# A change to a kernel

A Trainium2 kernel in Tile. Each change is traced through the code before it is run; then its result is given, and at the end why.

## The reference

~~~python
import math
import jax, jax.numpy as jnp
from jax import lax
import numpy as np
D_MODEL = 1024
BATCH = 1
SEQ = 512
DEPTH = 1
MEM_LEN = 256
EPS = 1e-6
S5_WIDTH = 512
S5_GROUP = 16
S5_GROUPS = S5_WIDTH // S5_GROUP
S5_STATE = 64
SGU_WIDTH = 1024
SGU_HEADS = 8
SGU_HEAD_DIM = SGU_WIDTH // SGU_HEADS
CHUNK = 128
XATTN_HEADS = 4
XATTN_HEAD_DIM = D_MODEL // XATTN_HEADS
D_FF = ((8 * D_MODEL // 3 + 255) // 256) * 256
OFF_U = S5_WIDTH
OFF_V = OFF_U + SGU_WIDTH
OFF_GA = OFF_V + SGU_WIDTH
OFF_GB = OFF_GA + D_MODEL
IN_COLS = OFF_GB + D_MODEL
kernel_name = "hybrid_s5_gmlp_gated_encoder"
def rms_norm(x, g):
    xf = x.astype(jnp.float32)
    y = xf * lax.rsqrt(jnp.mean(xf * xf, axis=-1, keepdims=True) + EPS)
    return (y * g.astype(jnp.float32)).astype(x.dtype)
def layer_norm(x, g, b):
    xf = x.astype(jnp.float32)
    mu = jnp.mean(xf, axis=-1, keepdims=True)
    xc = xf - mu
    y = xc * lax.rsqrt(jnp.mean(xc * xc, axis=-1, keepdims=True) + EPS)
    return (y * g.astype(jnp.float32) + b.astype(jnp.float32)).astype(x.dtype)
def _linear_recurrence(e1, e2):
    a1, b1 = e1
    a2, b2 = e2
    return a1 * a2, a2 * b1 + b2
def s5_scan(u, lam_re, lam_im, log_step, b_re, b_im, c_re, c_im, reverse):
    f32 = jnp.float32
    seq = u.shape[0]
    lam = lax.complex(lam_re.astype(f32), lam_im.astype(f32))
    step = jnp.exp(log_step.astype(f32))[:, None]
    lam_bar = jnp.exp(lam * step)
    b = lax.complex(b_re.astype(f32), b_im.astype(f32))
    b_bar = ((lam_bar - 1.0) / lam)[..., None] * b
    bu = jnp.einsum('gpc,lbgc->lbgp', b_bar, u.astype(jnp.complex64))
    a = jnp.broadcast_to(lam_bar[None, None], (seq, 1) + lam_bar.shape)
    _, states = lax.associative_scan(_linear_recurrence, (a, bu), axis=0, reverse=reverse)
    c = lax.complex(c_re.astype(f32), c_im.astype(f32))
    return jnp.einsum('gcp,lbgp->lbgc', c, states).real
def s5_branch(xa, lam_re, lam_im, log_step, b_re, b_im, c_re, c_im, d, w_glu):
    f32 = jnp.float32
    bsz, seq, _ = xa.shape
    u = xa.astype(f32).reshape(bsz, seq, S5_GROUPS, S5_GROUP).transpose(1, 0, 2, 3)
    y = d.astype(f32).reshape(S5_GROUPS, S5_GROUP) * u
    for direction, reverse in ((0, False), (1, True)):
        y = y + s5_scan(u, lam_re[direction], lam_im[direction], log_step[direction],
                        b_re[direction], b_im[direction], c_re[direction], c_im[direction],
                        reverse)
    y = jax.nn.gelu(y.transpose(1, 0, 2, 3).reshape(bsz, seq, S5_WIDTH))
    y = y * jax.nn.sigmoid(y @ w_glu.astype(f32))
    return y.astype(xa.dtype)
def sgu_branch(zu, zv, ln_g, ln_b, w_s, bias):
    bsz, seq, _ = zu.shape
    zu = jax.nn.gelu(zu)
    zv = layer_norm(jax.nn.gelu(zv), ln_g, ln_b)
    zv = zv.reshape(bsz, seq // CHUNK, CHUNK, SGU_HEADS, SGU_HEAD_DIM)
    sv = jnp.einsum('hts,bnshd->bnthd', w_s, zv) + bias.T[None, None, :, :, None]
    return zu * sv.reshape(bsz, seq, SGU_WIDTH)
def memory_cross_attention(hn, memn, w_q, w_k, w_v, w_o):
    bsz, seq, _ = hn.shape
    q = (hn @ w_q).reshape(bsz, seq, XATTN_HEADS, XATTN_HEAD_DIM)
    k = (memn @ w_k).reshape(bsz, MEM_LEN, XATTN_HEADS, XATTN_HEAD_DIM)
    v = (memn @ w_v).reshape(bsz, MEM_LEN, XATTN_HEADS, XATTN_HEAD_DIM)
    s = jnp.einsum('blhd,bmhd->bhlm', q, k).astype(jnp.float32) * (XATTN_HEAD_DIM ** -0.5)
    p = jax.nn.softmax(s, axis=-1).astype(v.dtype)
    o = jnp.einsum('bhlm,bmhd->blhd', p, v).reshape(bsz, seq, D_MODEL)
    return o @ w_o
def swiglu(hn, w_gate, w_up, w_down):
    return (jax.nn.silu(hn @ w_gate) * (hn @ w_up)) @ w_down
def setup_inputs(seed: int = 0) -> dict:
    key = jax.random.key(seed)
    ks = iter(jax.random.split(key, 40))
    f32 = jnp.float32
    def nrm(shape, scale):
        return jax.random.normal(next(ks), shape, f32) * scale
    def gain(shape):
        return 1.0 + nrm(shape, 0.02)
    L, G, P, C, H = DEPTH, S5_GROUPS, S5_STATE, S5_GROUP, SGU_HEADS
    n_idx = jnp.arange(P, dtype=f32)
    lam_re = -0.5 + nrm((L, 2, G, P), 0.01)
    lam_im = math.pi * n_idx + nrm((L, 2, G, P), 0.01)
    log_step = jax.random.uniform(next(ks), (L, 2, G), f32, math.log(1e-3), math.log(1e-1))
    return {
        "x": nrm((BATCH, SEQ, D_MODEL), 1.0),
        "mem": nrm((BATCH, MEM_LEN, D_MODEL), 1.0),
        "mix_norm_g": gain((L, D_MODEL)),
        "w_in": nrm((L, D_MODEL, IN_COLS), D_MODEL ** -0.5),
        "s5_lam_re": lam_re,
        "s5_lam_im": lam_im,
        "s5_log_step": log_step,
        "s5_b_re": nrm((L, 2, G, P, C), (2 * C) ** -0.5),
        "s5_b_im": nrm((L, 2, G, P, C), (2 * C) ** -0.5),
        "s5_c_re": nrm((L, 2, G, C, P), (2 * P) ** -0.5),
        "s5_c_im": nrm((L, 2, G, C, P), (2 * P) ** -0.5),
        "s5_d": nrm((L, S5_WIDTH), 1.0),
        "s5_w_glu": nrm((L, S5_WIDTH, S5_WIDTH), S5_WIDTH ** -0.5),
        "sgu_ln_g": gain((L, SGU_WIDTH)),
        "sgu_ln_b": nrm((L, SGU_WIDTH), 0.02),
        "sgu_w": nrm((L, H, CHUNK, CHUNK), 0.5 * CHUNK ** -0.5),
        "sgu_bias": 1.0 + nrm((L, H, CHUNK), 0.02),
        "w_proj_a": nrm((L, S5_WIDTH, D_MODEL), S5_WIDTH ** -0.5),
        "w_proj_b": nrm((L, SGU_WIDTH, D_MODEL), SGU_WIDTH ** -0.5),
        "w_out": nrm((L, D_MODEL, D_MODEL), D_MODEL ** -0.5),
        "xattn_norm_g": gain((L, D_MODEL)),
        "mem_norm_g": gain((D_MODEL,)),
        "w_q": nrm((L, D_MODEL, D_MODEL), D_MODEL ** -0.5),
        "w_k": nrm((L, D_MODEL, D_MODEL), D_MODEL ** -0.5),
        "w_v": nrm((L, D_MODEL, D_MODEL), D_MODEL ** -0.5),
        "w_xo": nrm((L, D_MODEL, D_MODEL), D_MODEL ** -0.5),
        "ffn_norm_g": gain((L, D_MODEL)),
        "w_gate": nrm((L, D_MODEL, D_FF), D_MODEL ** -0.5),
        "w_up": nrm((L, D_MODEL, D_FF), D_MODEL ** -0.5),
        "w_down": nrm((L, D_FF, D_MODEL), D_FF ** -0.5),
        "final_norm_g": gain((D_MODEL,)),
    }
def reference(x, mem, mix_norm_g, w_in, s5_lam_re, s5_lam_im, s5_log_step, s5_b_re, s5_b_im,
              s5_c_re, s5_c_im, s5_d, s5_w_glu, sgu_ln_g, sgu_ln_b, sgu_w, sgu_bias,
              w_proj_a, w_proj_b, w_out, xattn_norm_g, mem_norm_g, w_q, w_k, w_v, w_xo,
              ffn_norm_g, w_gate, w_up, w_down, final_norm_g):
    memn = rms_norm(mem, mem_norm_g)
    h = x
    for i in range(DEPTH):
        n = rms_norm(h, mix_norm_g[i])
        proj = n @ w_in[i]
        xa = proj[..., :OFF_U]
        zu = proj[..., OFF_U:OFF_V]
        zv = proj[..., OFF_V:OFF_GA]
        gate_a = jax.nn.sigmoid(proj[..., OFF_GA:OFF_GB])
        gate_b = jax.nn.sigmoid(proj[..., OFF_GB:])
        ya = s5_branch(xa, s5_lam_re[i], s5_lam_im[i], s5_log_step[i], s5_b_re[i], s5_b_im[i],
                       s5_c_re[i], s5_c_im[i], s5_d[i], s5_w_glu[i])
        yb = sgu_branch(zu, zv, sgu_ln_g[i], sgu_ln_b[i], sgu_w[i], sgu_bias[i])
        merged = gate_a * (ya @ w_proj_a[i]) + gate_b * (yb @ w_proj_b[i])
        h = h + merged @ w_out[i]
        h = h + memory_cross_attention(rms_norm(h, xattn_norm_g[i]), memn,
                                       w_q[i], w_k[i], w_v[i], w_xo[i])
        h = h + swiglu(rms_norm(h, ffn_norm_g[i]), w_gate[i], w_up[i], w_down[i])
    return rms_norm(h, final_norm_g)
_drawn_inputs = setup_inputs
def setup_inputs(seed=0):
    import zlib
    import numpy as np
    out = dict(_drawn_inputs(seed))
    spreads = {}
    factors = {'mix_norm_g': 4.973,
     's5_lam_re': 64.0,
     's5_lam_im': 27.456,
     's5_log_step': 27.8,
     's5_b_re': 38.816,
     's5_b_im': 38.68,
     's5_c_re': 38.816,
     's5_c_im': 38.144,
     'sgu_ln_g': 8.0,
     'sgu_ln_b': 8.0,
     'sgu_bias': 7.868,
     'xattn_norm_g': 8.0,
     'mem_norm_g': 8.0,
     'ffn_norm_g': 16.855,
     'final_norm_g': 7.673}
    for name, (base, spread) in spreads.items():
        noise = np.random.default_rng([zlib.crc32(name.encode()), seed]).standard_normal(out[name].shape)
        drawn = base * np.exp(spread * noise) if base else spread * noise
        out[name] = __import__('jax').numpy.asarray(drawn.astype(out[name].dtype))
    for name, factor in factors.items():
        out[name] = (out[name] * factor).astype(out[name].dtype)
    return out
~~~

## The kernel

This version passes the check below. Parts that the changes do not touch are left out, as marked.

~~~python
import math
from contextlib import ExitStack
import concourse.bass as bass
import concourse.tile as tile
from concourse import mybir
from concourse._compat import with_exitstack
from concourse.masks import make_identity
F32 = mybir.dt.float32
F32R = mybir.dt.float32r
AF = mybir.ActivationFunctionType
ALU = mybir.AluOpType
AX = mybir.AxisListType
PSUM = bass.MemoryType.PSUM
DRAM = bass.MemoryType.DRAM
P = 128
D = 1024
T = 512
NT = T // P
KD = D // P
M = 256
NM = M // P
# ... lines 22 to 24 left out
C = 16
# ... lines 26 to 36 left out
NCH = T // Q
# ... lines 38 to 45 left out
def hybrid_layer_kernel(
    ctx: ExitStack,
# ... lines 48 to 50 left out
    w_proj_a, w_proj_b, w_out, xattn_norm_g, mem_norm_g, w_q, w_k, w_v, w_xo,
    ffn_norm_g, w_gate, w_up, w_down, final_norm_g,
    out,
):
    nc = tc.nc
    x, mem, out = x[0], mem[0], out[0]
    w_in, w_glu, w_proj_a, w_proj_b, w_out = w_in[0], s5_w_glu[0], w_proj_a[0], w_proj_b[0], w_out[0]
    w_q, w_k, w_v, w_xo = w_q[0], w_k[0], w_v[0], w_xo[0]
    w_gate, w_up, w_down = w_gate[0], w_up[0], w_down[0]
    cp = ctx.enter_context(tc.tile_pool(name="const", bufs=1))
    wp = ctx.enter_context(tc.tile_pool(name="weights", bufs=3))
    sp = ctx.enter_context(tc.tile_pool(name="slots", bufs=1))
    np_ = ctx.enter_context(tc.tile_pool(name="norm", bufs=2))
    dp = ctx.enter_context(tc.tile_pool(name="scratch", bufs=1, space=DRAM))
    pm = ctx.enter_context(tc.tile_pool(name="pmain", bufs=5, space=PSUM))
    pa = ctx.enter_context(tc.tile_pool(name="paux", bufs=3, space=PSUM))
    def bank(name):
# ... lines 68 to 76 stand in the diff
        halved[0] = hi, lo
        return hi
    pinned, halved = [False], [None]
    in_order = tc.keep_in_program_order
    LOADS, SPLITS, FAR = 3, 2, 7
# ... lines 82 to 95 stand in the diff
        tc.add_manual_dep(ins.ins, first.ins.name, mybir.DependencyInfo(
            mybir.DependencyClass.NoSync, mybir.DependencyReason.DATA), reason="order of the casts")
    APART = (48, 112)
    def halves_at(t, k, n, off):
        return tuple(t[:, i * k * n + o:(i + 1) * k * n + o].rearrange("p (k n) -> p k n", k=k)
                     for i, o in enumerate(off))
    sums_pool = [None]
    def sums_place(i, k, n, off=(0, 0)):
        return halves_at(sums_pool[0].tile([P, 2 * k * n + 128], F32R, tag=f"s{i}", name=f"s{i}", bufs=1), k, n, off)
# ... lines 105 to 111 stand in the diff
            for i in range(0, k, k // parts):
                ins = nc.sync.dma_start(got["raw"][:, i:i + k // parts], block(w, kb + i, k // parts, c0, n))
# ... lines 114 to 127 stand in the diff
    stp, powers = [None], []
    scratch, begun_sums = [None], {}
    def plan_unit(w, c0, ordered=False, lazy=False, borrow=False):
        kh = KD // 2
        b = lambda i, j: block(w, i * kh, kh, c0 + 256 * j, 256)
        r = {}
        def fresh(nm):
            if borrow and nm == "b21":
                r[nm] = scratch[0].rearrange("p a (b c) -> p (a b) c", c=256)
                return r[nm]
            r[nm] = (wp if nm == "b11" else stp[0]).tile([P, kh, 256], F32, tag="raw" if nm == "b11" else nm,
                                                         name=nm, bufs=3 if nm == "b11" else 2)
            return r[nm]
        def plain(nm, src):
            def f():
                ins = nc.sync.dma_start(fresh(nm), src)
                if ordered:
                    in_order(ins)
            return f
        def onto(nm, src):
            def f():
                add = nc.gpsimd.dma_start(r[nm], src, accum_op=ALU.add)
                if ordered and len(powers) >= NT:
# ... lines 151 to 155 left out
        def make(nm, *then):
            def f():
                ops = halves(r[nm])
                if then and not lazy:
                    tt(*then)
                return ops
            return f
        def sixth():
            ops = make("t", "b11", "t", "b11", ALU.subtract)()
# ... lines 165 to 167 left out
        if lazy:
            for q, then in ((6, ("t", "t", "b22", ALU.add)), (7, ("b11", "t", "b11", ALU.subtract)),
                            (4, ("t", "t", "b21", ALU.add))):
                begun_sums[q] = lambda x=then: in_order(nc.vector.tensor_tensor(r[x[0]], r[x[1]], r[x[2]], x[3]))
        return {q: ((w, c0, q), loads, made) for q, loads, made in (
            (1, [(4, plain("b11", b(0, 0)))], make("b11")),
            (2, [(4, plain("b21", b(1, 0)))], make("b21")),
            (5, [(7, plain("t", b(0, 0))), (5, onto("t", b(0, 1))), (5, plain("b22", b(1, 1)))],
             make("t", "t", "t", "b22", ALU.add)),
            (6, [], sixth),
            (7, [], make("b11")),
            (4, [], make("t")),
            (3, [], make("b22")))}
    PSRC = {1: (0, 0), 2: (1, 0), 3: (1, 1)}
    def pair_block(w, i, j, n):
        return block(w, i * KD // 2, KD // 2, 512 * n + 256 * j, 256)
# ... lines 184 to 186 left out
    def plan_pair(w, sums, early):
        ahead, spare = (LOADS, 0) if early else (LOADS + 1, 2)
        for b, (q, n) in enumerate( ((1, 0), (5, 0), (2, 0), (6, 0), (1, 1), (7, 0), (2, 1), (4, 0)) + (
                ((6, 1), (3, 0)) if early else ((3, 0), (6, 1))) + ((7, 1), (5, 1), (4, 1), (3, 1))):
            got = {}
            def load(q=q, n=n, got=got, other=b % (3 + spare) > 2):
                got["raw"] = (xsp[0] if other else wp).tile([P, KD // 2, 256], F32, tag="xs" if other else "raw",
                                                           name="wraw", bufs=2 if other else 3)
                nc.sync.dma_start(got["raw"], pair_block(w, *PSRC[q], n) if q in PSRC else sums[q, n])
            plan.append(((w, 512 * n, q), [(ahead, load)], lambda got=got: halves(got.pop("raw"))))
    msum = {q: dp.tile([P, KD // 2, 256], F32, name=f"msum{q}") for q in (4, 5, 6, 7)}
    def mixed_block(i, j):
        return block((w_gate, w_up)[j], i * KD // 2, KD // 2, FS, 256)
    def plan_mixed():
        def entry(q, tag, ahead):
            got = {}
            def load():
                got["raw"] = (wp if tag == "raw" else stp[0]).tile([P, KD // 2, 256], F32, tag=tag, name="wraw",
                                                                   bufs=3 if tag == "raw" else 2)
                in_order(nc.sync.dma_start(got["raw"], mixed_block(*PSRC[q]) if q in PSRC else msum[q]))
            def make():
                ops = halves(got.pop("raw"), 1 if q == 1 else None)
                if q == 1:
                    behind(cast[0], xo_cast[0])
                return ops
            return (w_gate, FS, q), [(ahead, load)], make
        return {q: entry(q, tag, ahead) for q, tag, ahead in (
            (1, "raw", 4), (2, "b21", 4), (5, "t", 7), (6, "b22", 5), (7, "raw", 5), (4, "b21", 5), (3, "b22", 4))}
    def plan_units(units, down):
        made = [plan_mixed()] + [plan_unit(*u, ordered=i < 2, lazy=i == 0, borrow=i == 1) for i, u in enumerate(units[1:])]
        plan.extend(made[n][q] for n, q in LEAD)
        for i, m in list(enumerate(made))[2:]:
            nx = made[i + 1] if i + 1 < len(made) else {}
            between = [nx[1]] if nx else down[:1]
            plan.extend([m[5], m[6]] + between + [m[7], nx[2] if nx else down[1], m[4], m[3]])
        plan.extend(down[2:])
# ... lines 223 to 225 left out
    def down_block(i, jc, c):
        row, k = (4 * c + 2 * i, 2) if c < CHUNKS - 1 else (NF - 2 + i, 1)
        return block(w_down, row, k, 512 * (1 - jc), 512)
    def down_sum(q, c):
        return dsum[q][:, 2 * c:min(2 * c + 2, NF // 2), :]
    def plan_sums(places):
        jobs = []
        pairs = {5: ((0, 0), (0, 1)), 7: ((0, 1), (1, 1)), 6: (None, (1, 1)), 4: (None, (1, 0))}
        for w, sums, qs in ((w_proj_b, bsum, (5, 7, 6)), (w_q, qsum, (5,)), (w_proj_b, bsum, (4,)), (w_q, qsum, (7, 6, 4))):
            for q in qs:
                first, more = pairs[q]
                for n in range(2):
                    jobs.append((sums[q, n], sums[q + (-1 if q == 6 else 2), n] if first is None else
                                 pair_block(w, *first, n), pair_block(w, *more, n)))
        for q, i, jc, more in ((5, 0, 0, lambda c: down_block(0, 1, c)), (7, 0, 1, lambda c: down_block(1, 1, c)),
                               (6, 1, 1, lambda c: down_sum(5, c)), (4, 1, 0, lambda c: down_sum(6, c))):
            for c in range(CHUNKS):
                jobs.append((down_sum(q, c), down_block(i, jc, c), more(c)))
        for q in (5, 7, 6, 4):
            first, more = pairs[q]
            jobs.append((msum[q], msum[q + (-1 if q == 6 else 2)] if first is None else mixed_block(*first), mixed_block(*more)))
        assert len(jobs) == len(places)
# ... lines 248 to 253 stand in the diff
                got = {}
                def load(q=q, c=c, got=got):
                    src = down_block(*DSRC[q], c) if q in DSRC else down_sum(q, c)
                    got["raw"] = wp.tile([P, 2, 512], F32, tag="raw", name="wraw", bufs=3)[:, :src.shape[1]]
                    nc.sync.dma_start(got["raw"], src)
                def make(q=q, c=c, got=got):
                    make_tokens(q, c)
                    return halves(got.pop("raw"))
                entries.append(((w, q, c), [(LOADS, load)], make))
    plan_tok(w_in, OFF_V, KD, parts=2)
    for c0 in range(0, SW, 256):
        plan_feat(w_in, c0, KD)
    plan_tok(w_in, OFF_V + 512, KD)
    first_copy = len(plan)
    for c0 in range(0, D, 256):
        plan_feat(w_in, OFF_GA + c0, KD)
    for c0 in range(0, GW, 256):
        plan_feat(w_in, OFF_U + c0, KD)
    for c0 in range(0, D, 256):
        plan_feat(w_in, OFF_GB + c0, KD)
    plan_pair(w_proj_b, bsum, True)
    for c0 in range(0, SW, 256):
# ... lines 276 to 285 stand in the diff
    plan_tok(w_xo, 0, KD)
    xo_cast = []
    for i in range(4):
        plan_block(w_xo, 2 * i, 2, 512, 512, place=(None, None, 2, 4)[i], ordered=True,
                   then=xo_cast.append if i == 1 else None)
    FS = 2560
    UNITS = [(w_gate, FS)] + [(w, c0) for c0 in range(0, FS, 512) for w in (w_gate, w_up)]
    LEAD = ((0, 1), (1, 1), (0, 2), (2, 1), (1, 2), (2, 2), (0, 5), (1, 5), (0, 6), (1, 6), (0, 7), (1, 7), (0, 4), (0, 3),
            (1, 4), (1, 3))
    down_tokens, down_plan = [], []
# ... lines 296 to 304 stand in the diff
        used_w[0] += 1
        assert len(plan[i][0]) == len(key) and plan[i][0][1:] == key[1:] and plan[i][0][0] is key[0]
        for j in range(i, min(i + FAR + 1, len(plan))):
            begin(j, i)
            if j - 1 >= len(tiles) and j - 1 <= i + SPLITS:
                split_w(j - 1)
        for j in range(len(tiles), min(i + SPLITS + 1, len(plan))):
            split_w(j)
        tile_, tiles[i] = tiles[i], None
        return tile_
    def begin(j, i):
        loads = plan[j][1]
        while loads and j - loads[0][0] <= i:
            loads.pop(0)[1]()
    def load_raw(j):
        begin(j, j)
    def split_w(j):
        tiles.append(plan[j][2]())
    def little(a, b):
        return nc.tensor.matmul(aux("idle")[0:16, 0:16], a[:, 0:16], b[:, 0:16], start=True, stop=True)
    def mm3(ps, a, b, start, stop, free=False, turn=False, parted=False):
        for i, (x, y) in enumerate(((0, 0), (0, 1), (1, 0))):
            m = nc.tensor.matmul(ps, a[x], b[y], start=start and i == 0, stop=stop and i == 2, skip_group_check=free)
            if turn:
                in_order(m)
            if parted and i < 2:
                if i:
                    behind(m, idle)
                else:
                    idle = little(a[0], b[0])
                    behind(idle, m)
    def feat(w, c0, act, nk, evac, n=T, kpt=4, parts=1, ps=None, part=None):
        if part is not None:
            for kb in range(0, nk, kpt):
                feat_block(ps, (kb,) + next_w(w, kb, kpt, c0, 256), act, nk, kpt, part[0], not part[1])
                tick(2.6)
# ... lines 341 to 344 left out
        ps = ps or [bank("pf0"), bank("pf1")]
        ws = []
        for kb in range(0, nk, kpt):
            ws.append((kb,) + next_w(w, kb, kpt, c0, 256))
            if parts == 1:
                feat_block(ps, ws.pop(), act, nk, kpt, slice(0, n))
                tick(5.2 * n / T)
        for i in range(parts if parts > 1 else 0):
            for x in ws:
                feat_block(ps, x, act, nk, kpt, slice(i * n // parts, (i + 1) * n // parts))
            tick(5.2 * len(ws) / parts)
        for j in range(2):
            evac(c0 // P + j, j, ps[j][:, :n])
    def feat_block(ps, x, act, nk, kpt, tsl, fresh=True):
        kb, hi, lo = x
        for j in range(2):
            cs = slice(j * P, (j + 1) * P)
            for k in range(kpt):
                kk = kb + k
                mm3(ps[j][:, tsl], (hi[:, k, cs], lo[:, k, cs]), (act[0][:, kk, tsl], act[1][:, kk, tsl]),
                    kk == 0 and fresh, kk == nk - 1, not fresh)
    RATE = 0.8
    def tokm(w, c0, act, nk, evac, ntok=NT, last=2, kpt=2, cut=None, t0=0, parted=False):
        toks = range(t0, t0 + ntok)
        ps = {t: bank(f"pt{t - t0}") for t in toks}
        nw = nk // kpt
        held = []
        full = slice(0, 512)
        for wi in range(nw):
            hi, lo = next_w(w, wi * kpt, kpt, c0, 512)
            held.append((wi, hi, lo))
            if wi < nw - last:
                todo, held = held, []
                for t in toks:
                    end = cut is not None and t == ntok - 1 and wi == nw - last - 1
                    tok_block(ps[t], t, todo, act, kpt, full, wi == 0, end)
                    if end:
                        cut(None, ps[t])
                tick(1.3 * ntok)
        for t in toks:
            if cut is not None and t == ntok - 1:
                for i in range(2):
                    p = aux("pcut", (P, 256))
                    tok_block(p, t, held, act, kpt, slice(256 * i, 256 * i + 256), True, True)
                    cut(i, p)
            else:
                tok_block(ps[t], t, held, act, kpt, full, nw == last, True, parted=parted and t == toks[-1])
                evac(t, ps[t])
            tick(1.3 * len(held))
    def tok_block(ps, t, ws, act, kpt, cs, first, final, turn=False, parted=False):
        tsl = slice(t * P, (t + 1) * P)
        for i, (wi, hi, lo) in enumerate(ws):
            for k in range(kpt):
                kk = wi * kpt + k
# ... lines 399 to 411 left out
    def tick(us=5.2):
        side["now"] += us / 5.2
        run_due()
        side["credit"] = min(side["credit"] + us * side["rate"], us)
        while side["credit"] > 0.0 and side["gen"] is not None:
            try:
                used = next(side["gen"])
            except StopIteration:
                side["gen"] = None
                return
            if used is None:
                side["credit"] = 0.0
                return
            side["credit"] -= used
    def gain(src, name, late=False):
# ... lines 427 to 437 left out
    def sum_sq(dst, src, sq=None, bias=0.0):
        if sq is None:
            sq = np_.tile([P, 512], F32, tag="ev", name="sq", bufs=2)
        act = nc.scalar.activation(sq[:, :src.shape[-1]], src, AF.Square, bias=bias, accum_out=dst)
        if pinned[0]:
            in_order(act)
# ... lines 444 to 451 left out
    HALF = (slice(0, 512), slice(512, 1024))
# ... lines 453 to 457 left out
    def rms_scale(src, g, dst, ss=None):
# ... lines 459 to 461 left out
    def turn_halves(src, part=(0, 1)):
# ... lines 463 to 469 left out
    def to_feat(src, hi, lo, tsl, full=None, skip=None, part=(0, 1), copied=False):
# ... lines 471 to 480 left out
    xsp = [None]
    def norm_feat(src, g, hi, lo, tsl, ss=None, full=None, skip=None):
        xs = xsp[0].tile([P, D], F32, tag="xs", name="xs", bufs=2)
# ... lines 484 to 486 left out
    NEAR, AWAY = {"A": 0, "B": 0, "C": 16, "D": 0, "E": 16}, {"A": 48, "B": 48, "C": 0, "D": 48, "E": 0}
    def slot(tag, shape, dt, name, place=NEAR):
        n = math.prod(shape[1:])
        t = sp.tile([P, KD * T + ROOM[tag]], dt, tag=tag, name=name)[:, place[tag]:place[tag] + n]
        return t.rearrange("p (a b c) -> p a b c", a=shape[1], b=shape[2]) if len(shape) == 4 else (
            t.rearrange("p (a b) -> p a b", a=shape[1]))
    def token_slot(name, place=NEAR):
        return tuple(slot(tag, (P, KD, T), F32R, name, place) for tag in "BC")
# ... lines 495 to 518 left out
    first_w = {i: [wp.tile([P, 2, 512], F32R, tag=n, name=f"w{n}", bufs=3) for n in ("hi", "lo")] for i in range(3)}
    def first_products(t, w, k):
        ts = slice(t * P, (t + 1) * P)
        kk = 2 * w + k
        hi, lo = first_w[w]
        mm3(pt[t], (xn_hi[:, kk, ts], xn_lo[:, kk, ts]), (hi[:, k], lo[:, k]), kk == 0, False, turn=pinned[0])
    def first_rows():
        sums, roots, facs, turned = {}, {}, {}, {}
        raw = [plan[i][3].pop("raw") for i in range(3)]
# ... lines 528 to 542 left out
        def sc(t, q):
            xs = xt[:, t, HALF[q]]
# ... lines 545 to 552 left out
        def hi(t, q):
            in_order(nc.scalar.copy(feat_part(xn_hi, t, q), turned[t, q]))
        def lo(t, q):
# ... lines 556 to 571 left out
        for step in ORDER.split():
# ... lines 573 to 588 left out
    def s5_setup():
# ... lines 590 to 600 left out
        for i, src in enumerate((s5_lam_re, s5_lam_im)):
            nc.sync.dma_start(lrows[G * i:G * i + G], src[0].rearrange("d g p -> g d p"))
        ps = aux("plam", (P, 2, G))
# ... lines 604 to 608 left out
        for c0 in range(0, C, C // 2):
# ... lines 610 to 614 left out
        for i, src in enumerate((s5_c_re, s5_c_im)):
# ... lines 616 to 635 left out
        a, rho, th, n, sn, hs, cs = (small() for _ in range(7))
# ... lines 637 to 645 left out
        A_.activation(hs, th, AF.Sin, scale=0.5)
# ... lines 647 to 649 left out
        t0, t1 = small(), small()
# ... lines 651 to 670 left out
        for src in (pr, pi):
# ... lines 672 to 981 left out
        xa = np_.tile([P, Q, NCH], F32, tag="ev", name="xa", bufs=2)
        nc.scalar.copy(xa, ps.rearrange("p (n l) -> p l n", l=Q)[:, ::-1, :])
        nc.sync.dma_start(ud[m * P:(m + 1) * P], xa)
    for c0 in range(0, SW, 256):
# ... lines 986 to 991 left out
    def layer_norm(t):
        nm, ss, ms, r = (np_.tile([P, 1 + (k == "ss")], F32, tag=k, name=k, bufs=2) for k in ("nm", "ss", "ms", "r"))
# ... lines 994 to 1031 left out
    gad = dp.tile([KD, P, T], F32, name="gad")
    def ga_evac(m, j, ps):
        z = np_.tile([P, T], F32, tag="ev", name="gas", bufs=2)
# ... lines 1035 to 1042 left out
    for c0 in range(OFF_GA, OFF_GB, 256):
# ... lines 1044 to 1047 left out
        ps = bank("psv")
# ... lines 1049 to 1057 left out
    K0, K1, T0, T1 = slice(0, 4), slice(4, 8), slice(0, 256), slice(256, 512)
    zf = []
    def zu_evac(m, j, ps):
        h = m - OFF_U // P
        if h < 4:
            if j == 0:
                zf.append(np_.tile([P, 2, T], F32, tag="gain", name="zf", bufs=2))
            z, ts = zf[-1][:, j, :], T0
        else:
            z, ts = np_.tile([P, T], F32, tag="ev", name="zu", bufs=2), slice(0, T)
# ... lines 1068 to 1074 left out
        t = np_.tile([P, 2, 256], F32, tag="ev", name="s3", bufs=2)
        nc.vector.tensor_tensor(t, zf[i][:, :, T0], zf[i][:, :, T1], ALU.subtract)
        split(yb_hi[:, k, T1], yb_lo[:, k, T1], t)
    for c0 in range(OFF_U, OFF_V, 256):
        feat(w_in, c0, xn, KD, zu_evac)
    def product(ps, u, q, start, ops):
        hi, lo = next_w(u[0], u[1], q)
# ... lines 1082 to 1099 left out
        t = np_.tile([P, 2, 256], F32, tag="ev", name=name, bufs=2)
        nc.scalar.copy(t, x)
        return t
    def minus(x, t):
        nc.vector.tensor_tensor(t, x, t, ALU.subtract)
        return t
    part = slot("A", (P, KD, T), F32, "part")
    def gb_evac(m, j, ps):
        in_order(nc.scalar.activation(part[:, m - OFF_GB // P, :], ps, AF.Sigmoid))
    bops = {q: (yb_hi[:, ks, ts], yb_lo[:, ks, ts])
            for q, ks, ts in ((1, K0, T0), (2, K1, T0), (7, K0, T1), (4, K1, T1))}
    def pair_sum(i):
        lw = slice(2 * i + 4, 2 * i + 6)
        z0, z1 = zf[i][:, :, T0], zf[i][:, :, T1]
        for yb_ in yb:
            nc.vector.tensor_tensor(z1, z1, yb_[:, lw, T1].bitcast(F32), ALU.subtract)
        nc.vector.tensor_tensor(z0, z1, z0, ALU.subtract)
    def last_sum(i):
        k, lw, z0 = slice(2 * i, 2 * i + 2), slice(2 * i + 4, 2 * i + 6), zf[i][:, :, T0]
        for yb_ in yb:
            nc.vector.tensor_tensor(z0, z0, yb_[:, lw, T0].bitcast(F32), ALU.add)
        split(bops[3][0][:, k], bops[3][1][:, k], z0)
    for i in range(2):
        later(1 + 1.5 * i, lambda i=i: pair_sum(i))
    for c0 in range(0, D, 256):
        feat(w_in, OFF_GB + c0, xn, KD, gb_evac)
    s12 = slot("C", (P, 4, 4, 256), F32R, "s12", AWAY)
    s4 = slot("B", (P, 2, 4, 256), F32R, "s4", AWAY)
    bops[5], bops[6], bops[3] = (s12[:, 0], s12[:, 1]), (s12[:, 2], s12[:, 3]), (s4[:, 0], s4[:, 1])
    for q, ts in ((5, T1), (6, T0)):
        for i in range(2):
            k = slice(2 * i, 2 * i + 2)
            split(bops[q][0][:, k], bops[q][1][:, k], zf[i][:, :, ts])
    def gated(n, f, ts, src):
        dst = part[:, 4 * n + 2 * f:4 * n + 2 * f + 2, ts]
# ... lines 1135 to 1142 left out
    gated(0, 0, T0, bv)
# ... lines 1144 to 1147 left out
    b_product(x1, 1, 1, True)
    v1 = seed(x1)
    store_outputs(1)
    for i in range(2):
        last_sum(i)
    b_product(bx, 0, 7)
    u3 = kept(bx, "u3")
    b_product(v1, 1, 2)
    store_outputs(1)
    gated(1, 0, T0, v1)
    gated(0, 1, T1, minus(bq, u3))
    b_product(bx, 0, 4)
    gated(0, 0, T1, bx)
    b_product(x1, 1, 6)
    u1 = zf[0][:, :, T0]
    nc.scalar.copy(u1, x1)
# ... lines 1164 to 1175 stand in the diff
    gated(0, 1, T0, minus(bq, u2))
    b_product(x1, 1, 7)
    u3 = kept(x1, "u3")
    for m in range(4):
        in_order(nc.scalar.copy(yg_hi[:, m, :], ygt[:, m, :]))
        nc.vector.tensor_tensor(yg_lo[:, m, :], ygt[:, m, :], yg_hi[:, m, :].bitcast(F32), ALU.subtract)
    bq = unit_bank("bq")
    b_product(bq, 1, 5, True)
    gated(1, 1, T1, minus(bq, u3))
    b_product(x1, 1, 4)
# ... lines 1186 to 1193 stand in the diff
        nc.vector.tensor_tensor(z2.rearrange("p n l -> p l n"), ps.rearrange("p (l n) -> p l n", l=Q),
                                ygt[:, m, :].rearrange("p (l n) -> p l n", l=Q), ALU.mult)
        split(ya_hi[:, m, :], ya_lo[:, m, :], z2.rearrange("p n l -> p (n l)"))
# ... lines 1197 to 1226 stand in the diff
        nc.sync.dma_start(mt, mem[t * P:(t + 1) * P, :])
        later(0.5, lambda: mem_scale(t, mt))
    def mem_scale(t, mt):
        rms_scale(mt, g_mem, mt)
# ... lines 1231 to 1239 stand in the diff
            nc.vector.tensor_tensor(h[:, t, HALF[half]], h[:, t, HALF[half]], ps, ALU.add)
            sum_sq(hss[:, layer, t, half:half + 1], h[:, t, HALF[half]])
            if half == 1:
                fin(t, hss[:, layer, t, :])
            elif fin0 is not None:
                fin0(t)
        return f
# ... lines 1247 to 1255 stand in the diff
    vts = []
    def k_evac(m, j, ps):
        split(kt_hi[:, m, :], kt_lo[:, m, :], ps)
    def v_evac(half):
        def f(t, ps):
            if not vts:
                vt = ap_.tile([P, 2, NM, D], F32R, tag="vt", name="vt", bufs=1)
                vts.extend((vt[:, 0], vt[:, 1]))
            vt_hi, vt_lo = vts
            cs = slice(half * 512, half * 512 + 512)
            split(vt_hi[:, t, cs], vt_lo[:, t, cs], ps)
        return f
    hops = {q: (hn_hi[:, ks, ts], hn_lo[:, ks, ts])
            for q, ks, ts in ((1, K0, T0), (2, K1, T0), (7, K0, T1), (4, K1, T1))}
    sd, se = (sp.tile([P, KD * T + ROOM[tag]], F32R, tag=tag, name="hs" + tag.lower()) for tag in "DE")
    part_at = lambda t, i: t[:, i:i + 1024].rearrange("p (k n) -> p k n", k=4)
    hops[6], hops[5] = halves_at(sd, 4, 256, APART), halves_at(se, 4, 256, (0, 64))
    hops[3] = (part_at(sd, 2176 + APART[0]), part_at(se, 2048 + 64))
    def token_sums():
        h11, h12, h21, h22 = (hfull[:, k, t] for t in (T0, T1) for k in (K0, K1))
        for q, dst, x, y, op in ((5, h22, h21, h22, ALU.subtract), (7, h21, h11, h21, ALU.subtract),
                                 (6, h11, h22, h11, ALU.subtract), (3, h12, h12, h11, ALU.add)):
            nc.vector.tensor_tensor(dst, x, y, op)
            later(0.5 * len(sums), lambda q=q, dst=dst: split(*hops[q], dst))
            sums.append(q)
    sums = []
    later(2, token_sums)
    for c0 in range(0, D, 256):
        feat(w_k, c0, mn, KD, k_evac, n=M)
    for half in range(2):
        tokm(w_v, half * 512, mn, KD, v_evac(half), ntok=NM, parted=half == 1)
    qs = {}
    def query_part(hd, ts, src):
        if hd not in qs:
            qq = mq_tile("qq", 0).rearrange("p (h k t) -> p h k t", h=2, k=2)
            qs[hd] = (qq[:, 0], qq[:, 1])
        split(qs[hd][0][:, :, ts], qs[hd][1][:, :, ts], src)
    def scores(hd):
        q_hi, q_lo = qs.pop(hd)
        scale = XD ** -0.5
        prob = ap_.tile([P, NT, M], F32, tag="prob", name="prob", bufs=1) if hd % 2 == 0 else \
            np_.tile([P, NT, M], F32, tag="gain", name="prob", bufs=2)
        for i in range(2):
            ps = bank("psc").rearrange("p (t m) -> p t m", t=2)
            for tt in range(2):
                t = 2 * i + tt
                tsl = slice(t * P, (t + 1) * P)
                for k in range(2):
                    mm3(ps[:, tt, :], (q_hi[:, k, tsl], q_lo[:, k, tsl]),
                        (kt_hi[:, 2 * hd + k, :], kt_lo[:, 2 * hd + k, :]), k == 0, k == 1)
            mx, nm, sm, rs = (ap_.tile([P, 2], F32, tag=k, name=k, bufs=4) for k in ("mx", "nm", "sm", "rs"))
            nc.vector.tensor_reduce(mx, ps, AX.X, ALU.max)
            nc.vector.tensor_scalar(nm, mx, -scale, None, ALU.mult)
            for tt in range(2):
                nc.scalar.activation(prob[:, 2 * i + tt, :], ps[:, tt, :], AF.Exp, bias=nm[:, tt:tt + 1],
                                     scale=scale, accum_out=sm[:, tt:tt + 1])
            nc.vector.reciprocal(rs, sm)
            for tt in range(2):
                nc.vector.tensor_scalar(prob[:, 2 * i + tt, :], prob[:, 2 * i + tt, :], rs[:, tt:tt + 1], None, ALU.mult)
        return prob
    def turn(hd, prob):
        p_hi, p_lo = pts[hd] = tuple(ap_.tile([P, NM, T], F32R, tag=n, name=n, bufs=2) for n in ("p_hi", "p_lo"))
# ... lines 1318 to 1323 left out
        for mt, ps in enumerate(banks):
            split(p_hi[:, mt, :], p_lo[:, mt, :], ps.rearrange("p t m -> p (t m)"))
    def values(hd, p_hi, p_lo, parts=(0, 1), turn=False):
# ... lines 1327 to 1333 left out
    def query_product(ps, n, q, start=False):
# ... lines 1335 to 1384 left out
    ps = {t: bank(f"pt{t}") for t in range(NT)}
# ... lines 1386 to 1412 left out
    fp = ff.enter_context(tc.tile_pool(name="ffn", bufs=1))
    sums_pool[0] = fp
    sx = ExitStack()
    stp[0] = sx.enter_context(tc.tile_pool(name="units", bufs=2))
    full = fp.tile([P, KD, T], F32, tag="full", name="full", bufs=1)
    scaled = {}
    def scale_row(t, ss):
        xs = scaled[t] = xsp[0].tile([P, D], F32, tag="xs", name="xs", bufs=2)
        rms_scale(h[:, t, :], g_f, xs, ss)
    def turn_row(t):
# ... lines 1423 to 1425 left out
        xs = scaled.pop(t)
        for q, ps in turn_halves(xs).items():
            nc.scalar.copy(full[:, 4 * q:4 * q + 4, t * P:(t + 1) * P], ps)
    fin = add_evac(1, 1, scale_row)
    held, ps = [], {}
    def first_blocks(t):
        ps[t] = bank(f"pt{t}")
# ... lines 1433 to 1457 left out
    def acts(unit, f):
        if unit < 4:
            return (a_up, a_lo_)[f][:, 2 * unit:2 * unit + 2, :]
        if not rest:
            rest.append(fp.tile([P, KD, T], F32, tag="full", name="rest", bufs=1))
# ... lines 1463 to 1469 left out
    def fifth_part(t, between=None):
# ... lines 1471 to 1473 left out
        hi, lo = (x[:, :, r] for x in ops[5])
# ... lines 1475 to 1497 left out
    def copied(x, name):
        t = stp[0].tile([P, 2, 256], F32, tag="u2", name="u2", bufs=2) if name == "u2" else \
            np_.tile([P, 2, 256], F32, tag="ev", name="u3", bufs=2)
# ... lines 1501 to 1549 left out
    made, last_job = {}, []
# ... lines 1551 to 1554 left out
    def make_tokens(q, c):
# ... lines 1556 to 1558 left out
        hi, lo = made[q, c] = sums_place((1, 2, 4)[len(made) % 3], 4, 256)
        f, ts = {1: (0, T0), 5: (0, T1), 6: (0, T1), 2: (1, T0), 7: (0, T0), 3: (1, T0), 4: (1, T1)}[q]
        for src, ks in token_pieces(f, ts, c):
# ... lines 1562 to 1571 left out
    def rows_product(ps, q, c, ops_, ts, cs, start, stop, turn=False):
        hi, lo = ops_
        a = made[q, c // 2]
        for t in ts:
            tsl = slice(t * P, (t + 1) * P)
            for k in range(hi.shape[1]):
                kk = 2 * (c % 2) + k
# ... lines 1579 to 1581 left out
    def down_product(ps, q, start, chunks=range(CHUNKS)):
# ... lines 1583 to 1646 left out
    def finish(t):
        half = 1 - early[t]
# ... lines 1649 to 1669 left out
    def write(t, r):
        rows = out[t * P:(t + 1) * P]
        cs, hs = HALF[early[t]], HALF[1 - early[t]]
# ... lines 1673 to 1685 left out
        in_order(nc.scalar.activation(x, x, AF.Copy, scale=r))
# ... lines 1687 to 1689 left out
    def onto_h(ps, t0, half, op):
        for t in range(2):
            hs = h[:, t0 + t, HALF[half]]
# ... lines 1693 to 1741 left out
_OUTS = [((1, 512, 1024), "float32")]
def kernel(**inputs):
# ... lines 1744 to 1750 left out
    for name in _INS:
        a = _np.ascontiguousarray(inputs[name])
        arrays[f"in_{name}_dram"] = a
        args.append(nc.dram_tensor(f"in_{name}_dram", a.shape, _mybir.dt.from_np(a.dtype), kind="ExternalInput").ap())
    for i, (shape, dtype) in enumerate(_OUTS):
        dt = _mybir.dt.from_np(_np.dtype(dtype))
        args.append(nc.dram_tensor(f"out_{i}_dram", shape, dt, kind="ExternalOutput").ap())
# ... lines 1758 to 1760 left out
    got = tuple(r.results[0][f"out_{i}_dram"] for i in range(len(_OUTS)))
    return got[0]
~~~

## The check

Each version is built for the chip and then run in the instruction-level simulator with its race detector on. The run must end, and the outputs must be finite and agree with the reference within bounds. A version can fail by a data race, a semaphore race, a deadlock, NaN or inf, wrong values, a read of memory that it has not written, or a refusal by the build. The simulator fills memory that was never written with NaN and refuses most reads of bytes that still belong to an earlier tile. Tile gives a tile its slot at its first write; tiles of one tag take their slots in the order in which the code first writes them, while other ready work may be reordered; a deadlock over slots is found when the kernel is built.

## Change 1, to the kernel above

~~~diff
--- before.py
+++ after.py
@@ -68,9 +68,9 @@
         return pm.tile([P, 512], F32, tag="mm", name=name)
     def aux(name, shape=(P, 512)):
         return pa.tile(list(shape), F32, tag="aux", name=name)
-    def split(dst_hi, dst_lo, src):
+    def split(dst_hi, dst_lo, src, by=None):
         hi = nc.scalar.copy(dst_hi, src)
-        lo = nc.vector.tensor_tensor(dst_lo, src, dst_hi.bitcast(F32), ALU.subtract)
+        lo = (by or nc.vector).tensor_tensor(dst_lo, src, dst_hi.bitcast(F32), ALU.subtract)
         if pinned[0]:
             in_order(hi)
             in_order(lo)
@@ -82,14 +82,14 @@
     plan, tiles = [], []
     def block(w, kb, k, c0, n):
         return w[kb * P:(kb + k) * P, c0:c0 + n].rearrange("(k p) c -> p k c", p=P)
-    def halves(src, place=None):
+    def halves(src, place=None, by=None):
         _, k, n = src.shape
         if place is None:
             hi = wp.tile([P, k, n], F32R, tag="hi", name="whi", bufs=3)
             lo = wp.tile([P, k, n], F32R, tag="lo", name="wlo", bufs=3)
         else:
             hi, lo = sums_place(place, k, n)
-        cast[0] = split(hi, lo, src)
+        cast[0] = split(hi, lo, src, by)
         return hi, lo
     cast = [None]
     def behind(ins, first):
@@ -105,7 +105,7 @@
     def align(pool):
         pad = pool.tile([P, 48], F32, name="pad", bufs=1)
         nc.gpsimd.memset(pad, 0.0)
-    def plan_block(w, kb, k, c0, n, place=None, ordered=False, then=None, parts=1):
+    def plan_block(w, kb, k, c0, n, place=None, ordered=False, then=None, parts=1, by=None):
         got = {}
         def load():
             got["raw"] = wp.tile([P, k, n], F32, tag="raw", name="wraw", bufs=3)
@@ -114,14 +114,14 @@
                 if ordered:
                     in_order(ins)
         def make():
-            made = halves(got.pop("raw"), place)
+            made = halves(got.pop("raw"), place, by)
             if then is not None:
                 then(cast[0])
             return made
         plan.append(((w, kb, k, c0, n), [(LOADS, load)], make, got))
-    def plan_feat(w, c0, nk, kpt=4):
+    def plan_feat(w, c0, nk, kpt=4, by=(None, None)):
         for kb in range(0, nk, kpt):
-            plan_block(w, kb, kpt, c0, 256)
+            plan_block(w, kb, kpt, c0, 256, by=by[kb // kpt])
     def plan_tok(w, c0, nk, kpt=2, parts=1):
         for kb in range(0, nk, kpt):
             plan_block(w, kb, kpt, c0, 512, parts=parts if kb < 2 * kpt else 1)
@@ -248,6 +248,29 @@
         for (dst, src, more), (j, step) in zip(jobs, places):
             plan[j][1].append((0, lambda d=dst, x=src: tc.keep_in_program_order(nc.sync.dma_start(d, x))))
             plan[j + step][1].append((0, lambda d=dst, x=more: nc.gpsimd.dma_start(d, x, accum_op=ALU.add)))
+    OUT = (1, 2, 5, 6, 3, 7, 4)
+    oraw = {}
+    def out_block(i, jc, c):
+        return block(w_out, 4 * i + 2 * c, 2, 512 * (1 - jc), 512)
+    def out_load(i, jc, c):
+        in_order(nc.sync.dma_start(oraw[i, jc, c], out_block(i, jc, c)))
+    def out_first_sums():
+        for c in range(2):
+            nc.gpsimd.tensor_tensor(oraw[0, 1, c], oraw[0, 0, c], oraw[0, 1, c], ALU.add)
+        for c in range(2):
+            nc.gpsimd.tensor_tensor(oraw["s", c], oraw[1, 1, c], oraw[0, 1, c], ALU.add)
+    def plan_out():
+        for q in OUT:
+            for c in range(2):
+                def make(q=q, c=c):
+                    src = {1: (0, 0, c), 2: (1, 0, c), 5: (0, 1, c), 6: ("s", c), 3: (1, 1, c), 7: (0, 0, c), 4: (1, 0, c)}[q]
+                    made = halves(oraw[src], by=nc.gpsimd if c and q in OUT[3:] else None)
+                    if q == 1:
+                        nc.gpsimd.tensor_tensor(oraw[src], oraw["s", c], oraw[src], ALU.subtract)
+                    elif q == 2:
+                        nc.gpsimd.tensor_tensor(oraw[src], oraw["s", c], oraw[src], ALU.add)
+                    return made
+                plan.append(((w_out, q, c), [], make))
     def plan_down(w, make_tokens, entries):
         for q in DOWN:
             for c in range(CHUNKS):
@@ -276,10 +299,9 @@
         plan_feat(w_glu, c0, SW // P)
     for c0 in range(0, D, 256):
         plan_feat(w_proj_a, c0, SW // P)
-    for half in range(2):
-        plan_tok(w_out, half * 512, KD)
+    plan_out()
     for c0 in range(0, D, 256):
-        plan_feat(w_k, c0, KD)
+        plan_feat(w_k, c0, KD, by=(None, nc.gpsimd))
     for half in range(2):
         plan_tok(w_v, half * 512, KD)
     plan_pair(w_q, qsum, False)
@@ -296,9 +318,9 @@
     plan_down(w_down, lambda q, c: down_tokens[0](q, c), down_plan)
     plan_units(UNITS, down_plan)
     plan_sums([(5, 3), (7, 3), (9, 2), (13, 5), (14, 5), (16, 4)] + [(18 + 2 * i, 3) for i in range(8)] +
-              [(51 + 2 * i, 2) for i in range(4)] + [(85 + 3 * i, 3) for i in range(3)] +
-              [(95 + 2 * i, 2) for i in range(3)] + [(122 + 4 * i, 4) for i in range(16)] +
-              [(60, 2), (61, 3), (66, 4), (97, 2)])
+              [(57 + 3 * i, 4) for i in range(4)] + [(91 + 3 * i, 3) for i in range(3)] +
+              [(101 + 2 * i, 2) for i in range(3)] + [(128 + 4 * i, 4) for i in range(16)] +
+              [(68, 3), (70, 3), (72, 4), (103, 2)])
     used_w = [0]
     def next_w(*key):
         i = used_w[0]
@@ -1164,12 +1186,16 @@
     finish_side()
     store_outputs(NO)
     s5.close()
-    mgx = ExitStack()
-    mgp = mgx.enter_context(tc.tile_pool(name="merge", bufs=1))
-    align(mgp)
-    yg_hi = mgp.tile([P, 4, T], F32R, name="yg_hi")
-    yg_lo = mgp.tile([P, 4, T], F32R, name="yg_lo")
-    ygt = mgp.tile([P, 4, T], F32, name="ygt")
+    at = ExitStack()
+    xsp[0] = ctx.enter_context(tc.tile_pool(name="xs", bufs=2))
+    align(xsp[0])
+    ap_ = at.enter_context(tc.tile_pool(name="attn", bufs=1))
+    def mq_tile(name, off):
+        return ap_.tile([P, KD * M + 64], F32R, tag="mq", name=name, bufs=2)[:, off:off + KD * M]
+    yg_hi, yg_lo = (mq_tile(nm, off).rearrange("p (m t) -> p m t", m=4) for nm, off in (("yg_hi", 0), ("yg_lo", 64)))
+    shift = ap_.tile([P, APART[0]], F32, name="shift")
+    nc.gpsimd.memset(shift, 0.0)
+    ygt = ap_.tile([P, KD, T], F32, tag="vt", name="ygt", bufs=1)[:, 0:4]
     for m in range(4):
         nc.gpsimd.dma_start(ygt[:, m, :], yd[m].rearrange("p l n -> p (l n)"))
     b_product(bq, 0, 3)
@@ -1186,8 +1212,8 @@
     gated(1, 0, T1, x1)
     b_product(bq, 1, 3)
     gated(1, 1, T0, minus(bq, u1))
-    ya_hi = mgp.tile([P, 4, T], F32R, name="ya_hi")
-    ya_lo = mgp.tile([P, 4, T], F32R, name="ya_lo")
+    ya = slot("B", (P, KD, T), F32R, "ya")
+    ya_hi, ya_lo = ya[:, 0:4], ya[:, 4:8]
     def glu_evac(m, j, ps):
         nc.scalar.activation(ps, ps, AF.Sigmoid)
         z2 = np_.tile([P, NCH, Q], F32, tag="ev", name="glu2", bufs=2)
@@ -1197,30 +1223,44 @@
     for c0 in range(0, SW, 256):
         feat(w_glu, c0, (yg_hi, yg_lo), 4, glu_evac)
     g_mem, g_x = gain(mem_norm_g, "g_mem", True), gain(xattn_norm_g[0], "g_x", True)
+    gat = {}
+    gate_pairs = ap_.tile([P, 4, T], F32, tag="kt_hi", name="gat")
+    last_raw = ap_.tile([P, 2, 1024], F32, tag="kt_lo", name="oraw")
+    gat[2] = ap_.tile([P, 2, T], F32, tag="prob", name="gat2", bufs=1)
+    for c in (0, 1, 3):
+        gat[c] = gate_pairs[:, 2 * (c % 2):2 * (c % 2) + 2]
+    def gate_load(c):
+        in_order(nc.sync.dma_start(gat[c], gad[2 * c:2 * c + 2].rearrange("m p t -> p m t")))
+    cut = lambda t: t.rearrange("p (k n) -> p k n", k=2)
+    sum_raw = slot("C", (P, 4, 1024), F32, "osum")
+    for c in range(2):
+        oraw[0, 1, c], oraw["s", c], oraw[1, 1, c] = cut(sum_raw[:, c]), cut(sum_raw[:, 2 + c]), cut(last_raw[:, c])
+        for i, tag in enumerate(("p_hi", "p_lo")):
+            oraw[i, 0, c] = ap_.tile([P, 2, 512], F32, tag=tag, name="oraw", bufs=2)
+    for step in ("g0", (0, 0, 0), "g1", (0, 0, 1), (0, 1, 0), (0, 1, 1), "g2", (1, 1, 0), (1, 1, 1), (1, 0, 0), (1, 0, 1)):
+        gate_load(int(step[1])) if isinstance(step, str) else out_load(*step)
     mg_hi = slot("E", (P, KD, T), F32R, "mg_hi")
     mg_lo = slot("D", (P, KD, T), F32R, "mg_lo")
-    gat = {}
-    for c in range(KD // 2):
-        gat[c] = mgp.tile([P, 2, T], F32, tag="gat", name="gat", bufs=3)
-        in_order(nc.sync.dma_start(gat[c], gad[2 * c:2 * c + 2].rearrange("m p t -> p m t")))
+    mgf = ap_.tile([P, KD, T], F32, tag="vt", name="mgf", bufs=1)
+    m11, m12, m21, m22 = (mgf[:, k, t] for t in (T0, T1) for k in (K0, K1))
     def pa_evac(m, j, ps):
-        z = np_.tile([P, T], F32, tag="ev", name="mg", bufs=2)
+        z = mgf[:, m, :]
         nc.vector.tensor_tensor(z, ps, gat[m // 2][:, j, :], ALU.mult)
         nc.vector.tensor_tensor(z, z, part[:, m, :], ALU.add)
-        split(mg_hi[:, m, :], mg_lo[:, m, :], z)
+        ts = T0 if m < 4 else slice(0, T)
+        split(mg_hi[:, m, ts], mg_lo[:, m, ts], z[:, ts])
+        if m == 1:
+            gate_load(3)
+        if m in (5, 7):
+            k = slice(m - 5, m - 3)
+            nc.gpsimd.tensor_tensor(m22[:, k], m21[:, k], m22[:, k], ALU.subtract)
+            split(mg_hi[:, k, T1], mg_lo[:, k, T1], m22[:, k])
+    out_first_sums()
     for c0 in range(0, D, 256):
         feat(w_proj_a, c0, (ya_hi, ya_lo), 4, pa_evac)
-    mgx.close()
-    at = ExitStack()
-    xsp[0] = ctx.enter_context(tc.tile_pool(name="xs", bufs=2))
-    align(xsp[0])
-    ap_ = at.enter_context(tc.tile_pool(name="attn", bufs=1))
     h = slot("A", (P, NT, D), F32, "h")
     for t in range(NT):
         nc.sync.dma_start(h[:, t, :], x[t * P:(t + 1) * P, :])
-    hn_hi, hn_lo = token_slot("hn", AWAY)
-    def mq_tile(name, off):
-        return ap_.tile([P, KD * M + 64], F32R, tag="mq", name=name, bufs=2)[:, off:off + KD * M]
     mn_hi, mn_lo = (mq_tile(nm, APART[0]).rearrange("p (k t) -> p k t", k=KD) for nm in ("mn_hi", "mn_lo"))
     def mem_norm(t):
         mt = xsp[0].tile([P, D], F32, tag="xs", name="mt", bufs=2)
@@ -1231,9 +1271,6 @@
         later(1, lambda: to_feat(mt, mn_hi, mn_lo, slice(t * P, (t + 1) * P)))
     for t in range(NM):
         later(0.2 + t, lambda t=t: mem_norm(t))
-    shift = ap_.tile([P, APART[0]], F32, name="shift")
-    nc.gpsimd.memset(shift, 0.0)
-    hfull = ap_.tile([P, KD, T], F32, tag="vt", name="hfull", bufs=1)
     hss = cp.tile([P, 3, NT, 2], F32, name="hss")
     def add_evac(half, layer, fin, fin0=None):
         def f(t, ps):
@@ -1247,9 +1284,54 @@
     def feat_norm(g, hi, lo, full=None, skip=False):
         return lambda t, ss: norm_feat(h[:, t, :], g, hi, lo, slice(t * P, (t + 1) * P), ss, full,
                                        0 if skip and t >= 2 else None)
-    mg = (mg_hi, mg_lo)
-    for half in range(2):
-        tokm(w_out, half * 512, mg, KD, add_evac(half, 0, feat_norm(g_x, hn_hi, hn_lo, hfull, True)))
+    MGS = {1: (0, 0), 2: (4, 0), 5: (0, 256), 6: (0, 0), 3: (4, 0), 7: (0, 256), 4: (4, 256)}
+    def out_product(ps, q, start):
+        kb, t0 = MGS[q]
+        for c in range(2):
+            hi, lo = next_w(w_out, q, c)
+            for t in range(2):
+                ts = slice(t0 + t * P, t0 + t * P + P)
+                for k in range(2):
+                    kk = kb + 2 * c + k
+                    mm3(ps[t], (mg_hi[:, kk, ts], mg_lo[:, kk, ts]), (hi[:, k], lo[:, k]),
+                        start and c == k == 0, c == k == 1, True)
+            tick(2.7)
+    def onto_rows(ps, t0, half, op=ALU.add, done=False):
+        for t in range(t0, t0 + 2):
+            hs = h[:, t, HALF[half]]
+            nc.vector.tensor_tensor(hs, hs, ps[t - t0], op)
+            if done:
+                sum_sq(hss[:, 0, t, half:half + 1], hs)
+    ox, ov, oq = [bank(f"ox{t}") for t in range(2)], [bank(f"ov{t}") for t in range(2)], [bank("oq0"), aux("oq1")]
+    nc.gpsimd.tensor_tensor(m21, m11, m21, ALU.subtract)
+    out_product(ox, 1, True)
+    for t in range(2):
+        nc.scalar.copy(ov[t], ox[t])
+    nc.gpsimd.tensor_tensor(m22, m22, m11, ALU.subtract)
+    out_product(ov, 2, False)
+    split(mg_hi[:, K0, T0], mg_lo[:, K0, T0], m22)
+    onto_rows(ov, 0, 1, done=True)
+    nc.gpsimd.tensor_tensor(m12, m12, m22, ALU.add)
+    out_product(oq, 5, True)
+    split(mg_hi[:, K1, T0], mg_lo[:, K1, T0], m12)
+    onto_rows(oq, 2, 0)
+    out_product(ox, 6, False)
+    split(mg_hi[:, K0, T1], mg_lo[:, K0, T1], m21)
+    onto_rows(ox, 0, 0, ALU.subtract)
+    out_product(oq, 3, False)
+    onto_rows(oq, 0, 0, done=True)
+    hfull = ap_.tile([P, KD, T], F32, tag="vt", name="hfull", bufs=1)
+    hn_hi, hn_lo = token_slot("hn", AWAY)
+    normed = feat_norm(g_x, hn_hi, hn_lo, hfull, True)
+    for t in range(2):
+        normed(t, hss[:, 0, t, :])
+    out_product(ox, 7, False)
+    onto_rows(ox, 2, 0, ALU.subtract, True)
+    onto_rows(ox, 2, 1)
+    out_product(oq, 4, True)
+    onto_rows(oq, 2, 1, done=True)
+    for t in range(2, 4):
+        normed(t, hss[:, 0, t, :])
     mn = (mn_hi, mn_lo)
     kt_hi = ap_.tile([P, KD, M], F32R, name="kt_hi")
     kt_lo = ap_.tile([P, KD, M], F32R, name="kt_lo")
~~~

### Trace

1. Hunks in order.
- `split`, `halves`, `plan_block` and `plan_feat` take `by`, the engine of the low-half subtract.
- `plan_out` adds 14 entries keyed `(w_out, q, c)` over the `oraw` dict, in place of 8 token entries. `out_first_sums` adds on GpSimd.
- `w_k` blocks with kb=4 get their low half from GpSimd. The `plan_sums` places move.
- The `merge` pool goes. `xs` and `attn` open earlier; `yg` sits in tag `mq`, `ygt` in `vt`, `ya` in slot B.
- Gates `gat` move to tags `kt_hi` and `prob`; raw `w_out` goes to slot C and tags `kt_lo`, `p_hi`, `p_lo`.
- `pa_evac` writes `mgf` (tag `vt`), splits parts of it, and loads gate 3 late.
- Two `tokm` calls on `w_out` become seven `out_product` calls over PSUM tiles `ox`, `ov` (two `mm` each) and `oq` (one `mm`, one `aux`).

2. Is `by=nc.gpsimd` legal? Its sources are `oraw[src]` or `got.pop("raw")`, both SBUF, and so is `hi`. The Trainium skill's PSUM page bars GpSimd from PSUM; `mgf` and `sum_raw` are SBUF too. No operand is illegal on that count.

3. Is the weight plan consistent with its consumption? `OUT = (1, 2, 5, 6, 3, 7, 4)`, and the calls are 1, 2, 5, 6, 3, 7, 4 with c=0,1 in each. The keys have three parts and match `next_w(w_out, q, c)`. `next_w` splits up to two entries ahead, so the first out entry is made at the third `w_proj_a` entry. `out_first_sums()` precedes that feat loop and the loads precede it, so `oraw` is filled by then. The plan grows by 6, and 85→91, 95→101 and 122→128 follow that. The counts stay 4+2+8+4+3+3+16+4 places.

4. Weight sums. `out_block(i, jc, c)` takes rows of half i and columns `512 * (1 - jc)`, so B11=(0,0) lies in columns 512 up and B12=(0,1) in columns 0 up. The first sums give `oraw[0,1]` = B11+B12, then s = B22+B11+B12. After q=1 `oraw[0,0]` = s−B11 = B12+B22; after q=2 `oraw[1,0]` = s+B21. Each update follows its `halves` call in program order, so W1 and W2 are split from the untouched blocks.

5. Token sums. m11=T0,K0; m12=T0,K1; m21=T1,K0; m22=T1,K1. At m=5, k=0:2, and at m=7, k=2:4, `m22 = m21 - m22` = A21−A22, after the K1 rows were split over all T. Later m21=A11−A21, m22=A21−A22−A11, m12=A12+m22. `MGS` reads: 1 at K0,T0; 2 at K1,T0; 5 at K0,T1; 6 at K0,T0 rewritten; 3 at K1,T0 rewritten; 7 at K0,T1 rewritten; 4 at K1,T1. Each rewrite is emitted after the product that used the older value.

6. Do the products combine properly? U=P1+P6 = (A21−A22)s − A11(B12+B22). C11=P1+P2 from `ov` into tokens 0,1, half 1. C12=P5+P3−U: `ox` is subtracted, `oq` added, at half 0. C22=P5−U−P7 goes to tokens 2,3, half 0. C21=U+P7+P4 goes to tokens 2,3, half 1. Expanding gives A11B12+A12B22 for C12 and A21B11+A22B21 for C21. The algebra holds, and each `done` comes at the last add of its half.

7. `ov` is seeded by `nc.scalar.copy(ov[t], ox[t])` and then accumulated with `start=False`. The Trainium skill says on its PSUM page that ScalarE writes leave the written bits alone, so the bits must already be set. The preceding feats over `w_glu` and `w_proj_a` took 12 `mm` tiles, each started and written over all 512 columns by `mm3(ps[j][:, tsl], ...)`. Those reach all five slots, so on the printed lines the bits are set and the seed is added to.

8. PSUM slots: `ox` 2, `ov` 2 and `oq0` 1 are the five of `pm`; `oq1` takes one of three `aux`. First writes come in that order. What `turn_halves` allocates is left out; the later k feats wait for finished tiles.

9. Slot C: `sum_raw` holds 4·1024 = 4096 elements, equal to KD·T, at offset 16, after `s12`, whose products come earlier. `p_hi` and `p_lo` have two buffers, each 2·512 elements, used for c=0,1. `kt_hi` at [P,4,512] and [P,8,256] are both 8 KiB. Sizes agree.

10. Gates. `gat[c] = gate_pairs[:, 2 * (c % 2):2 * (c % 2) + 2]` for c in (0, 1, 3). By hand: c=0 gives rows 0:2; c=1 gives rows 2:4; c=3 gives 2·(3%2)=2, again rows 2:4. `gat[2]` has its own tile. So gates 3 and 1 share bytes, while gate 0's rows are never reused. Is gate 3 loaded after gate 1's last read?

11. `pa_evac` reads `gat[m // 2][:, j, :]`. First trip c0=0: m=0 and m=1 read `gat[0]`, then `if m == 1: gate_load(3)` emits a DMA of `gad[6:8]` into rows 2:4. Second trip c0=256: m=2 and m=3 read `gat[1]`, the same rows 2:4. Program order is therefore gate 1 load, gate 3 load, read for m=2,3. Tile orders the write after write and the read after write on these views of one tile, so no race arises; the reads get gate 3. Third trip, m=4,5: `gat[2]`, right. Last trip, m=6,7: `gat[3]`, right.

12. Does anything restore gate 1 between? The only other load is `"g1"` in the step list, before the feats, and nothing later writes it. So merged columns 256..511 are gated by the sigmoids of columns 768..1023. The load at m==1 suits rows 0:2, which are free by then, but the index names rows 2:4.

13. Size of the error: `mix_norm_g` is scaled by about 5, so gate inputs spread widely and the sigmoids are often near 0 or 1. A quarter of gate_a is swapped for unrelated values, multiplying `ya @ w_proj_a`. It passes through `w_out` into every column of h. All values stay finite.

14. Weighing: the algebra, PSUM seed and slot sizes close on the printed lines. A slot deadlock from the moved `plan_sums` places or the in-order loads cannot be excluded but has no printed evidence. The gate overwrite is certain on every schedule. The forecast is a run that ends with finite values that differ from the reference.

Verdict before the run: it gives wrong values (chance of passing: 4 in 100).

### Result

The version gave wrong values.

~~~text
output 0 (1, 512, 1024): relative error 1.157e-01 (under 2e-2 is asked for); farthest at (0, 301, 600): -8.870512008666992 for 3.7278528213500977
~~~

## Trying a fix

Steps 10 to 12 found this fault. The relative error 1.157e-01 of output 0 fits their swapped gates, mixed across columns by `w_out`. A repair can put gate 3 on gate 0's rows; `c % 3` does so and keeps the load at `m == 1`.

~~~diff
--- before.py
+++ after.py
@@ -1229,5 +1229,5 @@
     gat[2] = ap_.tile([P, 2, T], F32, tag="prob", name="gat2", bufs=1)
     for c in (0, 1, 3):
-        gat[c] = gate_pairs[:, 2 * (c % 2):2 * (c % 2) + 2]
+        gat[c] = gate_pairs[:, 2 * (c % 3):2 * (c % 3) + 2]
     def gate_load(c):
         in_order(nc.sync.dma_start(gat[c], gad[2 * c:2 * c + 2].rearrange("m p t -> p m t")))
~~~

Gates 0, 1 and 3 now take rows 0:2, 2:4 and 0:2. Gate 3 is loaded after the reads of gate 0 for m=0,1, and gate 1 stays whole for m=2,3. No size changes. The load now waits for the multiply of m=1 on the in-order queue, which depends only on work emitted before it, so a deadlock is unlikely. The products, recounted, give the right blocks; a smaller hidden error stays possible. Chance of passing: 90 in 100.

The patched version passed the check.

The pass confirms that moving gate 3 to gate 0's rows is enough for the simulator; the patched version was not run on a chip. The patch cures the fault. The load now overwrites gate 0's rows, and it is emitted after their last readers, m=0 and m=1, so it waits for them. No part of the change is given up, and the printed lines show no second place to mend.

## Why change 1 failed

The deciding rule is this: a view of a tile holds what was last written to its bytes in program order, and Tile keeps that order. Ordered accesses do not race, but they do not make the value the right one either.

Before the change, each gate had its own tile of tag `gat` with `bufs=3`, so Tile held a fourth load until a slot was free. A chip would compute the same wrong product (not run).

The trace in hindsight. The forecast of the trace was right. Steps 10 and 11 decided it, by running the index for c = 0, 1, 3 and the trips m = 0 to 7; step 12 closed the last escape.

Step 8's "First writes come in that order" holds: `ox` is written first by product 1, `ov` next by the copies, then `oq0` and `oq1` by product 5. `oq1` is in the separate `aux` tag, so among these six tiles the slot order ties only the five `mm` tiles to each other.

Step 7 rested on the 12 `mm` tiles: two `w_glu` calls times two banks give 4, and four `w_proj_a` calls times two give 8. Step 8 left `turn_halves` unseen. The patched version keeps the seed, the schedule places and the Strassen sums, and it passed, which settles step 14's deadlock doubt for the simulator.

To carry over. When separate rotating tiles are replaced by hand-indexed views of one tile with a late reload, evaluate the index for every key and check that every read of the old contents of the reload's rows is emitted before the reload.
